# A change to a kernel

A Trainium2 kernel in raw Bass. Each change is traced through the code before it is run; then its result is given, and at the end why.

## The inputs

From the reference program:

~~~python
D_MODEL = 1024
BATCH = 1
SEQ = 256
DEPTH = 1
HEAD_DIM = 128
HEADS_PER_GROUP = 4
ATTN_GROUPS = ((128, 1), (512, 4), (2048, 16))
N_ATTN_GROUPS = len(ATTN_GROUPS)
ATTN_HEADS = HEADS_PER_GROUP * N_ATTN_GROUPS
ATTN_QK_WIDTH = ATTN_HEADS * HEAD_DIM
ATTN_OUT_WIDTH = HEADS_PER_GROUP * HEAD_DIM
BLOCK = 128
ROPE_THETA = 500000.0
ROPE_DIM = HEAD_DIM // 4
SSM_WIDTH = 512
SSM_GROUP = 16
SSM_GROUPS = SSM_WIDTH // SSM_GROUP
SSM_STATE = 64
DT_MIN = 0.001
DT_MAX = 0.1
D_FF = -(-8 * D_MODEL // (3 * 256)) * 256
PLE_DIM = 256
EPS = 1e-6
IN_WIDTH = 3 * ATTN_QK_WIDTH + SSM_WIDTH + 2 * D_MODEL
DEPTH_2 = 2
GRID_W = 64
CTX_LEN = 256
N_MIXERS = 4
Q_BLOCK = 128
ROPE_THETA_2 = 10000.0
NORM_EPS = 1e-6
CONV_WIDTH = 31
CONV_PAD = CONV_WIDTH // 2
GQA_HEADS = 16
GQA_KV_HEADS = 4
GQA_GROUP = GQA_HEADS // GQA_KV_HEADS
GQA_HEAD_DIM = D_MODEL // GQA_HEADS
POOL_WINDOWS = (2, 4, 8, 16)
POOL_GROUP = D_MODEL // len(POOL_WINDOWS)
MLA_HEADS = 16
MLA_NOPE = 64
MLA_V = 64
def setup_inputs(seed=0):
    out = dict(first_inputs(seed))
    for name, value in second_inputs(seed + 1).items():
        if name != "x":
            out[name + "_2"] = value
    return out
def setup_inputs(seed=0):
    import zlib
    import numpy as np
    out = dict(_drawn_inputs(seed))
    spreads = {}
    factors = {'g_mix': 3.822,
     'a_re': 8.0,
     'a_im': 3.353,
     'log_dt': 3.443,
     'b_re': 4.783,
     'b_im': 4.719,
     'c_re': 4.659,
     'c_im': 4.687,
     'ctx_2': 4.027,
     'norm1_g_2': 5.177,
     'conv_b_dw_2': 8.0,
     'conv_ln_g_2': 5.015,
     'conv_ln_b_2': 8.0,
     'gqa_q_norm_2': 8.0,
     'gqa_k_norm_2': 8.0}
    for name, (base, spread) in spreads.items():
        noise = np.random.default_rng([zlib.crc32(name.encode()), seed]).standard_normal(out[name].shape)
        drawn = base * np.exp(spread * noise) if base else spread * noise
        out[name] = __import__('jax').numpy.asarray(drawn.astype(out[name].dtype))
    for name, factor in factors.items():
        out[name] = (out[name] * factor).astype(out[name].dtype)
    return out
~~~

## The kernel

This version passes the check below. Parts that the changes do not touch are left out, as marked.

~~~python
from contextlib import ExitStack
import numpy as np
import concourse.bass as bass
from concourse import mybir
ALU = mybir.AluOpType
ACT = mybir.ActivationFunctionType
F32 = mybir.dt.float32
F32R = mybir.dt.float32r
I32 = mybir.dt.int32
AX_X = mybir.AxisListType.X
P = 128
TR = 8
D = 1024
KD = D // P
T1 = 256
HD = 128
NHG = 4
# ... lines 18 to 36 left out
PHASES = [("in", 28), ("attnproj", 2), ("glu", 4), ("out", 4), ("ffn", 22), ("down", 11), ("ple", 5),
          ("pw1", 8), ("pw2", 4), ("ff1a", 16), ("ff2a", 16), ("qkv", 6), ("wo", 4), ("ff1b", 16), ("ff2b", 16)]
FIRST = {}
_b = 0
for _name, _n in PHASES:
    FIRST[_name] = _b
# ... lines 43 to 45 left out
U0, Q0, K0, V0, GATE0 = 0, 2, 8, 14, 20
MODS = 48
HALVES = 48
class Pos:
    def __init__(self, b, l, i=0):
        self.b, self.l, self.q, self.k, self.h = b + 4 * i, l + 4 * i, b // 4 + i, b % 4, l // 2 + 2 * i
        self.least = l
def each_block(eng, phase, body, roll=True):
    b0, n = FIRST[phase], COUNT[phase]
    l = 0
    while l < n:
        if roll and l >= 4 and (b0 + l) % 4 == 0 and n - l >= 8:
            quads = (n - l - 1) // 4
            with eng.Fori(0, quads) as i:
                for k in range(4):
                    body(Pos(b0 + l + k, l + k, i))
            l += 4 * quads
        else:
            body(Pos(b0 + l, l))
            l += 1
CONV_DVE = [0, 2, 4, 5, 6]
# ... lines 67 to 72 stand in the diff
          ("bmod", 96), ("qn", 1), ("kn", 1), ("dskip", 4), ("lr", 16), ("li", 16), ("ldt", 16), ("cc", 16)]
CW = sum(w for _, w in CONSTS)
def program(nc, I, out):
    ctx = ExitStack()
    with ctx:
        def sb(name, shape, dt=F32):
            return ctx.enter_context(nc.sbuf_tensor(name, shape, dt))
        def sem(name):
            return ctx.enter_context(nc.semaphore(name))
        raw = sb("raw", [P, RAW, BLK])
        whi = sb("whi", [P, 2, BLK], F32R)
        wlo = sb("wlo", [P, 2, BLK], F32R)
        ahi = sb("ahi", [P, 4096], F32R)
        alo = sb("alo", [P, 4096], F32R)
        X = sb("X", [P, 2, KD, T1])
        cst = sb("cst", [P, CW])
        C = {}
        at = 0
        for name, w in CONSTS:
            C[name] = cst[:, at:at + w]
            at += w
# ... lines 94 to 100 left out
        modrow = rstd[:, :].rearrange("p (r w) -> p r w", r=2)
        A = sb("A", [P, 22016])
        def area(start, n):
            return A[:, start:start + n]
# ... lines 105 to 128 left out
        modraw = area(o, 2048).rearrange("p (r w) -> p r w", r=2); o += 2048
# ... lines 130 to 136 left out
        rotb = msk[0:32, 1152:1664].rearrange("p (a t) -> p a t", a=2)
        powers = msk[:, 1664:1920].rearrange("p (n s j) -> p n s j", n=8, s=2)
        mix = area(0, 2048)
        glus = area(2048, 1024)
        glut = area(3072, 1024)
        hid1 = area(0, DFF // P * T1)
        sg1 = area(6144, 1024).rearrange("p (r w) -> p r w", r=2)
        tg1 = area(7168, 1024).rearrange("p (r w) -> p r w", r=2)
        pin = area(8192, 512)
        plep = area(6144, 2048)
        hid = area(0, 32 * 512)
        rl = area(16384, 1024).rearrange("p (r w) -> p r w", r=2)
        UPW = T1 + 30
        upad = area(0, 16 * UPW).rearrange("p (c s t) -> p c s t", c=KD, s=2)
        cacc = area(16 * UPW, 4096).rearrange("p (c s t) -> p c s t", c=KD, s=2)
        SB2 = 16 * UPW + 4096
        wdw = area(SB2, KD * 31).rearrange("p (c j) -> p c j", c=KD)
        sgc = area(SB2 + 248, 1024).rearrange("p (r w) -> p r w", r=2)
        ctp = area(SB2 + 248 + 1024, 1024).rearrange("p (r w) -> p r w", r=2)
        mean_s = area(SB2 + 2296, 512)
# ... lines 157 to 162 stand in the diff
        gtab = area(17408, 512).rearrange("p (s t) -> p s t", s=2)
        gt1 = area(4608, 1024).rearrange("p (r w) -> p r w", r=2)
        gt2 = area(5632, 1024).rearrange("p (r w) -> p r w", r=2)
        gsq = area(6656, 3072)
        pg = area(9728, 2048).rearrange("p (r a w) -> p r a w", r=2, a=2)
        ptg = area(11776, 2048).rearrange("p (r w) -> p r w", r=2)
        pb = [ctx.enter_context(nc.psum_tensor(f"bank{n}", [P, 512], F32)) for n in range(8)]
        landed = [sem(f"raw_landed{n}") for n in range(RAW)]
        whi_ready = sem("whi_ready")
# ... lines 172 to 177 stand in the diff
        mod_ready = sem("mod_ready")
        x_landed = sem("x_landed")
        cst_landed = sem("cst_landed")
        ssm_landed = sem("ssm_landed")
        mask_landed = sem("mask_landed")
        pos_landed = sem("pos_landed")
        ctx_landed = sem("ctx_landed")
        p_landed = sem("p_landed")
        dw_landed = sem("dw_landed")
        gtab_landed = sem("gtab_landed")
        out_stored = sem("out_stored")
        sq_ready = sem("sq_ready")
        sq_used = sem("sq_used")
        std_ready = sem("std_ready")
        rstd_ready = sem("rstd_ready")
        n_ready = sem("n_ready")
        nhi_ready = sem("nhi_ready")
        nlo_ready = sem("nlo_ready")
        evac = {name: sem("evac_" + name) for name, _ in PHASES}
        dch = sem("dve_chain")
# ... lines 198 to 282 left out
        def source(phase, p):
            l, odd = p.l, p.least % 2
            if phase == "in":
                return cols(I["w_in"], in_col(l), 256)
            if phase == "attnproj":
                return cols(I["w_attn_proj"], 512 * l, 512, 4)
            if phase == "glu":
                return cols(I["w_glu_b" if odd else "w_glu_a"], 512 * p.h, 512, 4)
            if phase == "out":
                return cols(I["w_out"], 256 * l, 256)
            if phase == "ffn":
                return cols(I["w_ffn_up" if odd else "w_ffn_gate"], 256 * p.h, 256)
            if phase == "down":
                return rows(I["w_ffn_down"], 2 * l)
            if phase == "ple":
                return rows(I["w_ple_proj"], 0) if p.least == 0 else cols(I["w_ple_gate"], 256 * (l - 1), 256)
            if phase == "pw1":
                return cols(I["pw1"], (D if odd else 0) + 256 * p.h, 256)
            if phase == "pw2":
                return cols(I["pw2"], 256 * l, 256)
            if phase in ("ff1a", "ff1b"):
                return cols(I["w_ff1"][int(phase == "ff1b")], 256 * l, 256)
            if phase in ("ff2a", "ff2b"):
                return rows(I["w_ff2"][int(phase == "ff2b")], 2 * l)
            if phase == "qkv":
                return cols(I["w_qkv"], D + 256 * l if p.least < 2 else 256 * (l - 2), 256)
            return cols(I["w_o"], 256 * l, 256)
        @block.sync
        def _(sync):
            def load(phase, p):
                if p.b is not None and (p.least >= 4 or FIRST[phase] >= 4):
                    sync.wait_ge(wlo_ready, p.b - 3)
                src = source(phase, p)
# ... lines 316 to 327 stand in the diff
                    for l in range(28):
                        load(name, Pos(l, l))
                        if 2 <= l < 26:
                            load_mod(0, 2 * (l - 2))
                            load_mod(0, 2 * (l - 2) + 1)
                        if l == 4:
                            sync.dma_start(msk[:, 0:1152], I["masks"]).then_inc(mask_landed, 16)
                    continue
                if name == "out":
                    sync.wait_ge(s_used, TR)
                    sync.wait_ge(roped, 12)
                    sync.wait_ge(y_done, NTILE)
# ... lines 340 to 351 stand in the diff
                sync.dma_start(out[:, 2 * u:2 * u + 2, :], X[:, 0, 2 * u:2 * u + 2, :]).then_inc(out_stored, 16)
            sync.wait_ge(out_stored, 64)
        NU = [4, 4, 4, 8, 8, 8, 4]
        NBASE = [sum(NU[:r]) for r in range(8)]
        SQ_AT = [0, 8704, 8704, 14336, 0, 0, 0]
        NB_AT = [4096, 10752, 10752, 16384, 4096, 4096, 4096]
        def unit(t, r, u):
            return t[:, 0, 2 * u:2 * u + 2, :] if NU[r] == 4 else t[:, :, u, :]
        def ring(at, u):
            return area(at + 512 * (u % 4), 512).rearrange("p (a t) -> p a t", a=2)
        def flat(at, u):
            return area(at + 512 * (u % 4), 512)
        def squares(act, r, waits):
            for u in range(NU[r]):
                for s, v in waits(u):
                    act.wait_ge(s, v)
                if u >= 4:
                    act.wait_ge(sq_used, NBASE[r] + u - 3)
                act.activation(ring(SQ_AT[r], u), unit(X, r, u), ACT.Square).then_inc(sq_ready, 1)
        def sums(pe, r):
            for u in range(NU[r]):
                pe.wait_ge(sq_ready, NBASE[r] + u + 1)
                s = flat(SQ_AT[r], u)
                if NU[r] == 4:
                    pe.matmul(pb[7][:, 0:256], C["ones"], s[:, 0:256], start=(u == 0), stop=False)
                    mm = pe.matmul(pb[7][:, 0:256], C["ones"], s[:, 256:512], start=False, stop=(u == 3))
                else:
                    mm = pe.matmul(pb[7][:, :], C["ones"], s, start=(u == 0), stop=(u == 7))
                mm.then_inc(sq_used, 1)
        def std(act, r):
            w = 256 if NU[r] == 4 else 512
            act.wait_ge(sq_used, NBASE[r + 1])
            act.activation(rstd[:, 0:w], pb[7][:, 0:w], ACT.Sqrt, scale=1.0 / D, bias=epsb).then_inc(std_ready, 1)
# ... lines 385 to 388 left out
        def lo_parts(pool, r):
            for u in range(NU[r]):
                pool.wait_ge(nhi_ready, NBASE[r] - 4 * (r > 2) + u + 1)
                pool.tensor_tensor(alo[:, 512 * u:512 * u + 512], flat(NB_AT[r], u),
                                   ahi[:, 512 * u:512 * u + 512].bitcast(F32), ALU.subtract).then_inc(nlo_ready, 1)
        def wait_norm(pe, r, kc=None):
            n = NU[r] if kc is None else (kc // 2 + 1 if NU[r] == 4 else kc + 1)
            pe.wait_ge(nlo_ready, NBASE[r] - 4 * (r > 2) + n)
        epsb = stat[:, 60:61]
        @block.scalar
        def _(act):
# ... lines 400 to 413 left out
            act.dma_start(cst[:, :], I["consts"]).then_inc(cst_landed, 16)
            act.dma_start(crw, I["ct"]).then_inc(ssm_landed, 16)
            act.dma_start(bl, I["bl"]).then_inc(ssm_landed, 16)
            act.dma_start(posw[:, 0, :].bitcast(I32), I["pos"]).then_inc(pos_landed, 16)
# ... lines 418 to 447 left out
            def attention_out(n):
                c0 = 2048 + 256 * (n // 2) + 128 * (n % 2)
                act.wait_ge(o_done, n + 1)
                act.activation(ahi[:, c0:c0 + 128], pb[6][:, 0:128], ACT.Copy).then_inc(ohi_ready, 1)
            def attention_early(n):
                if 0 <= n - 4 < TR:
                    attention_out(n - 4)
                if 0 <= n - 1 < TR:
                    attention_exp(n - 1)
            def attention_late(n):
                if 0 <= n - 2 < TR:
                    attention_pt(n - 2)
            def gelu(c):
                act.wait_ge(ysum_ready, c + 1)
                act.activation(u_s[:, c, :], u_s[:, c, :], ACT.Gelu_apprx_tanh).then_inc(gelu_ready, 1)
            def yhi(c):
                act.wait_ge(gelu_ready, c + 1)
                act.activation(ahi[:, 3072 + 256 * c:3328 + 256 * c], u_s[:, c, :], ACT.Copy).then_inc(yhi_ready, 1)
            def mod_rows(layer, m):
                n = 6 * layer + m
# ... lines 468 to 474 stand in the diff
                if l % 4 == 2 and l > 2:
                    mod_rows(0, (l - 6) // 4)
                attention_early(l - GATE0)
                ahead(p)
                bank = pb[l % 2][:, :].rearrange("p (a t) -> p a t", a=2)
                act.wait_ge(block_done, p.b + 1)
                if l < Q0:
                    act.activation(u_s[:, 2 * l:2 * l + 2, :], bank, ACT.Copy).then_inc(evac["in"], 1)
                elif l < K0:
                    act.activation(q_s[:, 2 * (l - Q0):2 * (l - Q0) + 2, :], bank, ACT.Copy).then_inc(evac["in"], 1)
                elif l < V0:
                    act.activation(k_s[:, 2 * (l - K0):2 * (l - K0) + 2, :], bank, ACT.Copy).then_inc(evac["in"], 1)
                elif l < GATE0:
                    if l == V0:
                        act.wait_ge(ct_ready, 1)
                    act.activation(v_s[:, :, 256 * (l - V0):256 * (l - V0) + 256], bank, ACT.Copy)\
                       .then_inc(evac["in"], 1)
                else:
                    if l == GATE0:
                        act.wait_ge(y_done, NTILE)
                    act.activation(gates[:, 2 * (l - GATE0):2 * (l - GATE0) + 2, :], bank, ACT.Tanh, scale=0.5)\
# ... lines 496 to 506 left out
            each_block(act, "attnproj", ahead)
            ph[0] = "glu"
            for l in range(4):
                p = Pos(FIRST["glu"] + l, l)
# ... lines 511 to 525 left out
            each_block(act, "out", ahead)
# ... lines 527 to 537 left out
            each_block(act, "ffn", act_ffn)
# ... lines 539 to 547 left out
            for l in (-2, -1):
                act.wait_ge(evac["ffn"], 2 * (l + 3))
                hidden_hi(l, FIRST["down"], 11, 512, hid1, 2048, l)
            def act_down(p):
                hidden_hi(p.l, FIRST["down"], 11, 512, hid1, 2048, p.least)
                ahead(p)
            act.wait_ge(evac["ffn"], 22)
            each_block(act, "down", act_down, roll=False)
# ... lines 556 to 562 left out
            for l in range(5):
                p = Pos(FIRST["ple"] + l, l)
# ... lines 565 to 576 left out
            act.dma_start(wdw, I["w_dw"]).then_inc(dw_landed, 16)
            hi_parts(act, 3)
            ph[0] = "pw1"
# ... lines 580 to 595 left out
                    if j == 0:
                        act.wait_ge(dw_landed, 16)
                        act.wait_ge(pad_ready, 1)
                        act.wait_ge(u_ready, c + 1)
                        act.activation(cacc[:, c, :, :], src, ACT.Identity, bias=C["convb"][:, c:c + 1],
                                       scale=wdw[:, c, 0:1]).then_inc(conv_init, 1)
                        continue
                    n = 30 * CONV_POOL.index(c) + j - 1
                    if n >= 2:
                        act.wait_ge(cp_used, n - 1)
                    act.activation(ctp[:, n % 2, :].rearrange("p (s t) -> p s t", s=2), src, ACT.Copy,
                                   scale=wdw[:, c, j:j + 1]).then_inc(cp_ready, 1)
            def act_pw1(p):
                ahead(p)
                if p.least % 2:
                    act.wait_ge(block_done, p.b + 1)
                    for m in range(2):
                        n = p.l - 1 + m
                        if n >= 2:
                            act.wait_ge(u_ready, n - 1)
# ... lines 616 to 627 stand in the diff
            for u in range(KD):
                act.wait_ge(cen_ready, u + 1)
                if u >= 4:
                    act.wait_ge(vsum_done, u - 3)
                act.activation(csq[:, u % 4, :], cacc[:, u, :, :].rearrange("p s t -> p (s t)"), ACT.Square)\
                   .then_inc(vsq_ready, 1)
            act.wait_ge(vsum_done, KD)
            act.activation(rstd[:, :], pb[6][:, :], ACT.Sqrt, scale=1.0 / D, bias=epsb).then_inc(lstd_ready, 1)
            for u in range(KD):
                act.wait_ge(lnx_ready, u + 1)
                act.activation(csq[:, u % 4, :], cacc[:, u, :, :].rearrange("p s t -> p (s t)"), ACT.Sigmoid)\
                   .then_inc(lns_ready, 1)
                if u >= 1:
                    v = u - 1
                    act.wait_ge(lny_ready, v + 1)
                    act.activation(ahi[:, 512 * v:512 * v + 512], cacc[:, v, :, :].rearrange("p s t -> p (s t)"),
                                   ACT.Copy).then_inc(lnhi_ready, 1)
            act.wait_ge(lny_ready, KD)
            act.activation(ahi[:, 512 * 7:4096], cacc[:, 7, :, :].rearrange("p s t -> p (s t)"),
                           ACT.Copy).then_inc(lnhi_ready, 1)
            mod_rows(1, 4)
            mod_rows(1, 5)
            ph[0] = "pw2"
            each_block(act, "pw2", ahead)
# ... lines 652 to 667 left out
            squares(act, 4, lambda u: [(evac["pw2"], u + 1)])
# ... lines 669 to 671 left out
            each_block(act, "ff1a", relus)
            def down2(name, hbase, w, u_at):
                ph[0] = name
                act.wait_ge(block_done, FIRST[name])
                base = FIRST[name]
# ... lines 677 to 683 left out
                each_block(act, name, body, roll=False)
# ... lines 685 to 689 left out
            for l in range(6):
                p = Pos(FIRST["qkv"] + l, l)
# ... lines 692 to 742 left out
            each_block(act, "wo", ahead)
# ... lines 744 to 747 left out
            each_block(act, "ff1b", relus)
            down2("ff2b", 32, 512, 2048)
        @block.vector
        def _(dve):
# ... lines 752 to 845 left out
            dve.wait_ge(nlo_ready, 4)
# ... lines 847 to 902 left out
                    i = dve.scalar_tensor_tensor(sm[:, 384 * kt:384 * kt + 384], pb[4 + kt][:, 0:384],
                                                 HD ** -0.5, mk, ALU.mult, ALU.add)
                i.then_inc(s_used, 1)
                dve.wait_ge(s_used, n + 1)
                link(dve.reduce_max(stat[:, 24:25], sm[:, 0:w], AX_X))
                dve.tensor_scalar(stat[:, n:n + 1], stat[:, 24:25], -1.0, None, ALU.mult).then_inc(nmax_ready, 1)
            def attention_scale(n):
                w = 384 if n % 2 == 0 else 768
                dve.wait_ge(exp_done, n + 1)
                link(dve.reciprocal(stat[:, 25:26], stat[:, 8 + n:9 + n]))
                dve.tensor_scalar(pr[:, n % 2, 0:w], pr[:, n % 2, 0:w], stat[:, 25:26], None, ALU.mult)\
                   .then_inc(pn_ready, 1)
            def attention_lo(n):
                c0 = 2048 + 256 * (n // 2) + 128 * (n % 2)
                dve.wait_ge(ohi_ready, n + 1)
                dve.tensor_tensor(alo[:, c0:c0 + 128], pb[6][:, 0:128], ahi[:, c0:c0 + 128].bitcast(F32),
                                  ALU.subtract).then_inc(olo_ready, 1)
            def attention(n):
                if 0 <= n - 4 < TR:
                    attention_lo(n - 4)
# ... lines 923 to 929 stand in the diff
                           (C["bmod"][:, MODS * layer:MODS * layer + MODS],)][0]
# ... lines 931 to 937 stand in the diff
                if Q0 <= l - 1 < V0:
                    rotate(l - 1 - Q0)
                attention(l - GATE0)
                ahead(Pos(l, l))
                if l in (9, 13, 17, 21):
                    ssm_out((l - 9) // 4)
                if 3 <= l < 3 + NTILE:
# ... lines 945 to 951 stand in the diff
                dve.wait_ge(block_done, p.b + 1)
                dve.wait_ge(gate_ready, 8)
                for s in range(2):
                    i = dve.tensor_tensor(mix[:, 1024 * p.l + 512 * s:1024 * p.l + 512 * s + 512],
                                          pb[2 * p.l + s][:, :],
                                          area(GATES, 4096)[:, 1024 * p.l + 512 * s:1024 * p.l + 512 * s + 512],
                                          ALU.mult)
                i.then_inc(evac["attnproj"], 1)
            each_block(dve, "attnproj", dve_attnproj)
            ph[0] = "glu"
            for l in range(4):
                p = Pos(FIRST["glu"] + l, l)
                ahead(p)
                if l % 2 == 0:
                    continue
                j = l // 2
                dve.wait_ge(gsig_ready, j + 1)
                for s in range(2):
                    i = dve.tensor_tensor(glut[:, 512 * s:512 * s + 512], glus[:, 512 * s:512 * s + 512],
                                          pb[4 + s][:, :], ALU.mult)
# ... lines 972 to 981 left out
            def add_to_x(name, p, bank):
                dve.wait_ge(block_done, p.b + 1)
                xu = X[:, 0, 2 * p.l:2 * p.l + 2, :]
                dve.tensor_tensor(xu, xu, bank[:, :].rearrange("p (a t) -> p a t", a=2), ALU.add)\
                   .then_inc(evac[name], 1)
                ahead(p)
            each_block(dve, "out", lambda p: add_to_x("out", p, pb[p.l]))
# ... lines 989 to 1002 left out
            each_block(dve, "ffn", dve_ffn)
            ph[0] = "down"
            each_block(dve, "down", ahead, roll=False)
            dve.wait_ge(block_done, FIRST["ple"])
# ... lines 1007 to 1017 left out
            for l in range(5):
                p = Pos(FIRST["ple"] + l, l)
# ... lines 1020 to 1029 left out
            def modulate_amul(layer, s, g):
                sc = mods[:, layer, 8 * s:8 * s + 8, :]
                gb = g.unsqueeze(2).broadcast_to([P, 8, 2])
                link(dve.scalar_tensor_tensor(amul[:, :, :], sc, 1.0, gb, ALU.add, ALU.mult))
            def norm_mod(r, layer, shift, g):
                modulate_amul(layer, shift + 1, g)
# ... lines 1036 to 1038 left out
                for u in range(NU[r]):
                    nb = ring(NB_AT[r], u)
                    if u >= 4:
                        dve.wait_ge(nlo_ready, nb0 + u - 3)
                    if NU[r] == 8:
                        link(dve.tensor_tensor(nb, X[:, :, u, :], rs, ALU.mult))
                        for s in range(2):
                            i = dve.tensor_scalar(nb[:, s, :], nb[:, s, :], amul[:, u, s:s + 1],
                                                  mods[:, layer, 8 * shift + u, s:s + 1], ALU.mult, ALU.add)
                    else:
                        link(dve.tensor_tensor(nb, X[:, 0, 2 * u:2 * u + 2, :],
                                               rstd[:, 0:256].unsqueeze(1).broadcast_to([P, 2, T1]), ALU.mult))
                        for a in range(2):
                            c = 2 * u + a
                            i = dve.tensor_scalar(nb[:, a, :], nb[:, a, :], amul[:, c, 0:1],
                                                  mods[:, layer, 8 * shift + c, 0:1], ALU.mult, ALU.add)
                    i.then_inc(n_ready, 1)
            norm_mod(3, 0, 0, C["g1"][:, 0:8])
            ph[0] = "pw1"
# ... lines 1058 to 1084 left out
            each_block(dve, "pw1", dve_pw1, roll=False)
            convolve(None, 1000)
            dve.wait_ge(msum_done, 1)
            link(dve.tensor_scalar(mean_s, pb[6][:, :], 1.0 / D, None, ALU.mult))
# ... lines 1089 to 1091 left out
            dve.wait_ge(lstd_ready, 1)
            link(dve.reciprocal(rstd[:, :], rstd[:, :]))
            for u in range(KD):
                cu = cacc[:, u, :, :].rearrange("p s t -> p (s t)")
                link(dve.tensor_tensor(cu, cu, rstd[:, :], ALU.mult))
                dve.tensor_scalar(cu, cu, C["lng"][:, u:u + 1], C["lnb"][:, u:u + 1], ALU.mult, ALU.add)\
                   .then_inc(lnx_ready, 1)
                if u >= 1:
                    v = u - 1
                    cv = cacc[:, v, :, :].rearrange("p s t -> p (s t)")
                    dve.wait_ge(lns_ready, v + 1)
                    dve.tensor_tensor(cv, cv, csq[:, v % 4, :], ALU.mult).then_inc(lny_ready, 1)
            cv = cacc[:, 7, :, :].rearrange("p s t -> p (s t)")
            dve.wait_ge(lns_ready, 8)
            dve.tensor_tensor(cv, cv, csq[:, 3, :], ALU.mult).then_inc(lny_ready, 1)
            def gated_add(layer, gate, c, s, src):
                xs = X[:, s, c, :]
                return dve.scalar_tensor_tensor(xs, src, mods[:, layer, 8 * gate + c, s:s + 1], xs,
                                                ALU.mult, ALU.add)
            ph[0] = "pw2"
# ... lines 1112 to 1119 stand in the diff
                    i.then_inc(evac["pw2"], 1)
                ahead(p)
            norm_mod(4, 0, 3, C["g2"][:, 0:8])
            ph[0] = "ff1a"
            def squares_ff(p):
                ahead(p)
            each_block(dve, "ff1a", squares_ff)
            ph[0] = "ff2a"
            each_block(dve, "ff2a", ahead)
            dve.wait_ge(block_done, FIRST["qkv"])
            for c in range(8):
                for s in range(2):
                    i = gated_add(0, 5, c, s, pb[c][:, 256 * s:256 * s + 256])
                i.then_inc(evac["ff2a"], 1)
            norm_mod(5, 1, 0, C["g1"][:, 8:16])
            ph[0] = "qkv"
            for l in range(6):
                ahead(Pos(FIRST["qkv"] + l, l))
            dve.wait_ge(gtab_landed, 16)
            for n in range(6):
# ... lines 1140 to 1189 left out
            for l in range(4):
                p = Pos(FIRST["wo"] + l, l)
# ... lines 1192 to 1198 left out
            each_block(dve, "ff1b", squares_ff)
            ph[0] = "ff2b"
            each_block(dve, "ff2b", ahead)
# ... lines 1202 to 1315 left out
        def _(pe):
# ... lines 1317 to 1323 left out
            def feature_block(p, kn, outs, at, t, chunk_wait=None):
                pe.wait_ge(wlo_ready, p.b + 1)
                (wh, wl), w = tiles(p, kn)
                for m in range(w // P):
                    for c in range(kn):
                        if chunk_wait and m == 0:
                            chunk_wait(c)
                        mm = three(outs(m), wh[:, c, P * m:P * m + P], wl[:, c, P * m:P * m + P],
                                   ahi[:, at + t * c:at + t * c + t], alo[:, at + t * c:at + t * c + t],
                                   c == 0, c == kn - 1)
                mm.then_inc(block_done, 1)
            def token_block(p, t, na):
                pe.wait_ge(wlo_ready, p.b + 1)
                (wh, wl), _ = tiles(p, KD)
                for a in range(na):
                    for c in range(KD):
                        x0 = t * c + P * a
                        bank = pb[(p.l % 2 if na == 2 else 2 + a // 2)]
                        mm = three(bank[:, 256 * (a % 2):256 * (a % 2) + 256], ahi[:, x0:x0 + P], alo[:, x0:x0 + P],
                                   wh[:, c, :], wl[:, c, :], c == 0, c == KD - 1)
                mm.then_inc(block_done, 1)
            def row_block(p, base, at, t, last, bank0=0):
                pe.wait_ge(wlo_ready, p.b + 1)
                (wh, wl), _ = tiles(p, 2)
                s = at + 2 * t * (p.least % 4)
                per = 512 // t
                for c in range(2):
                    for m in range(8):
                        o_ = pb[bank0 + m // per][:, t * (m % per):t * (m % per) + t]
                        mm = three(o_, wh[:, c, P * m:P * m + P], wl[:, c, P * m:P * m + P],
                                   ahi[:, s + t * c:s + t * c + t], alo[:, s + t * c:s + t * c + t],
                                   p.least == 0 and c == 0 and m % per == 0, last and c == 1,
                                   skip_group_check=True)
                mm.then_inc(block_done, 1)
# ... lines 1358 to 1378 stand in the diff
            sums(pe, 0)
            def ssm_bu(j):
                r = 32 * (j % 4)
                if j == 0:
                    pe.wait_ge(ssm_landed, 32)
                    pe.wait_ge(evac["in"], 2)
                if j >= 1:
                    pe.wait_ge(bu_used, j)
                for s in range(2):
                    mm = pe.matmul(half(2, s), bl[r:r + 32, j // 4, s, :], u_s[r:r + 32, j // 4, :],
                                   start=True, stop=True)
                mm.then_inc(bu_done, 1)
            def ssm_y(j):
                r, c = 32 * (j % 4), j // 4
                if j == 0:
                    pe.wait_ge(ct_ready, 1)
                if c >= 1:
                    pe.wait_ge(ysum_ready, c)
                pe.wait_ge(h_ready, j + 1)
                for s in range(2):
                    mm = pe.matmul(pb[6][r:r + 32, 256 * (c % 2):256 * (c % 2) + 256], ct[:, s, j, :],
                                   h_s[:, j % 2, s, :], start=(s == 0), stop=(s == 1))
                mm.then_inc(y_done, 1)
# ... lines 1402 to 1408 left out
            def scores(n):
# ... lines 1410 to 1414 left out
                for kt in range(1 + qt):
                    for g in range(NG):
                        mm = pe.matmul(pb[4 + kt][:, P * g:P * g + P], q_s[:, NHG * g + h, P * qt:P * qt + P],
                                       k_s[:, NHG * g + h, P * kt:P * kt + P], start=True, stop=True)
                mm.then_inc(s_done, 1)
            def turn_probs(n):
# ... lines 1421 to 1423 left out
                for kt in range(1 + n % 2):
                    for g in range(NG):
                        x0 = 384 * kt + P * g
                        mm = pe.transpose(pb[2 + kt][:, P * g:P * g + P], pr[:, n % 2, x0:x0 + P], C["ident"])
                mm.then_inc(pt_done, 1)
            def weigh(n):
# ... lines 1430 to 1436 left out
                for kt in range(1 + qt):
                    for g in range(NG):
                        mm = pe.matmul(pb[6][:, 0:128], v_s[:, kt, P * (NHG * g + h):P * (NHG * g + h) + P],
                                       pt[:, 384 * kt + P * g:384 * kt + P * g + P],
                                       start=(kt == 0 and g == 0), stop=(kt == qt and g == NG - 1))
                mm.then_inc(o_done, 1)
# ... lines 1443 to 1449 left out
            for l in range(28):
                p = Pos(l, l)
# ... lines 1452 to 1458 left out
                if 2 <= l < 26:
                    if l == 2:
                        pe.wait_ge(ct_ready, 1)
                    if l % 4 == 2 and l > 2:
                        mod_turn(0, (l - 6) // 4)
                    mod_piece(0, 2 * (l - 2))
                    mod_piece(0, 2 * (l - 2) + 1)
                if l == 26:
                    mod_turn(0, 5)
# ... lines 1468 to 1477 left out
            for l in range(2):
                feature_block(Pos(FIRST["attnproj"] + l, l), 4, lambda m: half(2 * l + m // 2, m % 2), 2048, T1)
            pe.wait_ge(ylo_ready, 4)
            pe.wait_ge(mod_ready, 1)
            for l in range(4):
                if l == 2:
                    pe.wait_ge(evac["glu"], 2)
                feature_block(Pos(FIRST["glu"] + l, l), 4, lambda m: half(4 + 2 * (l % 2) + m // 2, m % 2), 3072, T1)
            pe.wait_ge(evac["attnproj"], 2)
            for l in range(4):
                feature_block(Pos(FIRST["out"] + l, l), KD, lambda m: half(l, m), 0, T1,
# ... lines 1489 to 1495 left out
            each_block(pe, "ffn", pe_ffn)
            pe.wait_ge(evac["ffn"], 22)
            for l in range(11):
                pe.wait_ge(hlo_ready, l + 1)
                row_block(Pos(FIRST["down"] + l, l), 0, 2048, T1, l == 10)
            pe.wait_ge(plo_ready, 1)
            for l in range(5):
                p = Pos(FIRST["ple"] + l, l)
                if l == 0:
                    feature_block(p, 2, lambda m: half(4 + m // 2, m % 2), 3584, T1)
                else:
                    feature_block(p, KD, lambda m: half(l - 1, m), 0, T1,
                                  (lambda c: pe.wait_ge(xlo_ready, c // 2 + 1)) if l == 1 else None)
            pe.wait_ge(plep_ready, 1)
            sums(pe, 2)
            pe.wait_ge(std_ready, 3)
            sums(pe, 3)
            for l in range(8):
                p = Pos(FIRST["pw1"] + l, l)
                if l >= 4:
                    pe.wait_ge(u_ready, 2 * ((l - 4) // 2 + 1))
                feature_block(p, KD, lambda m: pb[2 * p.k + m][:, :], 0, 512,
                              (lambda c: wait_norm(pe, 3, c)) if l == 0 else None)
            pieces = list(range(HALVES))
            def mod_pieces(most):
                while pieces and most > 0:
                    t = pieces.pop(0)
                    most -= 1
# ... lines 1524 to 1538 stand in the diff
                elif c in CONV_POOL:
                    pe.wait_ge(cp_used, 30 * (CONV_POOL.index(c) + 1))
                else:
                    pe.wait_ge(conv_out, CONV_PE.index(c) + 1)
                mm = pe.matmul(pb[6][:, :], C["ones"], cacc[:, c, :, :], start=(i == 0), stop=(i == KD - 1))
            mm.then_inc(msum_done, 1)
            for u in range(KD):
                pe.wait_ge(vsq_ready, u + 1)
                pe.matmul(pb[6][:, :], C["ones"], csq[:, u % 4, :], start=(u == 0), stop=(u == KD - 1))\
                  .then_inc(vsum_done, 1)
                mod_pieces(1)
# ... lines 1550 to 1557 stand in the diff
            pe.wait_ge(evac["pw2"], 8)
            sums(pe, 4)
            def pe_ff1(p, one, r):
                if p.least >= 4:
                    pe.wait_ge(relu_ready, 32 + p.l - 3 if one else 2 * p.l - 6)
                feature_block(p, KD, (lambda m: half(p.k, m)) if one else (lambda m: pb[2 * p.k + m][:, :]), 0,
                              T1 if one else 512, (lambda c: wait_norm(pe, r, c)) if p.least == 0 else None)
            each_block(pe, "ff1a", lambda p: pe_ff1(p, False, 4))
            pe.wait_ge(relu_ready, 32)
            def pe_ff2(p, name, n, at, t):
                pe.wait_ge(hlo_ready, n + 1 + p.l)
                row_block(p, 0, at, t, p.least == COUNT[name] - 1)
            each_block(pe, "ff2a", lambda p: pe_ff2(p, "ff2a", 11, 0, 512))
            pe.wait_ge(evac["ff2a"], 8)
            sums(pe, 5)
            for l in range(6):
                p = Pos(FIRST["qkv"] + l, l)
                if l == 0:
                    feature_block(p, KD, lambda m: pb[m][:, :], 0, 512, lambda c: wait_norm(pe, 5, c))
                elif l == 1:
                    token_block(p, 512, 4)
                else:
                    pe.wait_ge(wlo_ready, p.b + 1)
                    (wh, wl), _ = tiles(p, KD)
                    for m in range(2):
                        for c in range(KD):
                            mm = three(half(2 + l, m), wh[:, c, P * m:P * m + P], wl[:, c, P * m:P * m + P],
                                       ahi[:, 512 * c:512 * c + 256], alo[:, 512 * c:512 * c + 256],
                                       c == 0, c == KD - 1)
                    mm.then_inc(block_done, 1)
# ... lines 1588 to 1601 left out
            def gscores(h):
# ... lines 1603 to 1608 left out
                for qt in range(2):
                    mm = pe.matmul(pb[2 * (h % 2) + qt][:, :], qg[l0:l0 + 64, c, P * qt:P * qt + P],
                                   kg[l0:l0 + 64, kh // 2, :], start=True, stop=True)
                mm.then_inc(s_done, 1)
            def gturn(h):
# ... lines 1614 to 1616 left out
                for qt in range(2):
                    for kt in range(4):
                        x0 = 256 * (kt % 2) + P * qt
                        mm = pe.transpose(pb[4 + kt // 2][:, x0:x0 + P], pg[:, h % 2, qt, P * kt:P * kt + P],
                                          C["ident"])
                mm.then_inc(pt_done, 1)
            def gweigh(h):
# ... lines 1624 to 1628 left out
                for kt in range(4):
                    mm = pe.matmul(pb[6 + h % 2][l0:l0 + 64, 0:256], vg[:, kt, 64 * kh:64 * kh + 64],
                                   ptg[:, h % 2, 256 * kt:256 * kt + 256], start=(kt == 0), stop=(kt == 3))
                mm.then_inc(o_done, 1)
# ... lines 1633 to 1640 left out
            for l in range(4):
                feature_block(Pos(FIRST["wo"] + l, l), KD, lambda m: half(l, m), 0, T1)
            sums(pe, 6)
            each_block(pe, "ff1b", lambda p: pe_ff1(p, True, 6))
            pe.wait_ge(relu_ready, 48)
            each_block(pe, "ff2b", lambda p: pe_ff2(p, "ff2b", 27, 2048, 256))
# ... lines 1647 to 1671 left out
def kernel(**a):
# ... lines 1673 to 1706 left out
    wqkv = np.concatenate([wq[:, :D].reshape(D, 2, 2, 4, 64).transpose(0, 1, 3, 2, 4).reshape(D, D), wq[:, D:]], axis=1)
    wo = a["gqa_w_o_2"][0].reshape(2, 2, 4, 64, D).transpose(0, 2, 1, 3, 4).reshape(D, D)
    arrays = dict(
# ... lines 1710 to 1715 left out
        pw1=a["conv_w_pw1_2"][0], pw2=a["conv_w_pw2_2"][0], w_qkv=wqkv, w_o=wo,
        w_mod=a["w_mod_2"], w_ff1=a["w_ff1_2"], w_ff2=a["w_ff2_2"])
# ... lines 1718 to 1727 left out
    return np.ascontiguousarray(got.transpose(2, 1, 0)).reshape(1, T1, D)
~~~

## The check

Each version is built for the chip and then run in the instruction-level simulator with its race detector on. The run must end, and the outputs must be finite and agree with the reference within bounds. A version can fail by a data race, a semaphore race, a deadlock, NaN or inf, wrong values, a read of memory that it has not written, or a refusal by the build. The simulator fills memory that was never written with NaN and refuses most reads of bytes that still belong to an earlier tile.

## Change 1, to the kernel above

~~~diff
--- before.py
+++ after.py
@@ -67,6 +67,7 @@
 CONV_POOL = [1, 3]
 CONV_PE = [7]
 TAPS = 31
+PRE, EV, LNP = 12, 4, 21
 CONV_ORDER = [0, 2, 1, 4, 3, 5, 7, 6]
 CONSTS = [("ident", 128), ("ones", 128), ("halves", 128), ("rotg", 128), ("invf", 1),
           ("gmix", 8), ("gffn", 8), ("gfinal", 8), ("convb", 8), ("lng", 8), ("lnb", 8), ("g1", 16), ("g2", 16),
@@ -157,6 +158,7 @@
         csq = area(SB2 + 2808, 2048).rearrange("p (r w) -> p r w", r=4)
         diag = area(14336, 1024).rearrange("p (r w) -> p r w", r=8)
         assert SB2 + 2808 + 2048 <= 14336
+        modraw1 = area(15872, 6144).rearrange("p (r w) -> p r w", r=6)
         qg = area(0, 2048).rearrange("p (c t) -> p c t", c=8)
         kg = area(2048, 1024).rearrange("p (c t) -> p c t", c=2)
         vg = area(3072, 1024).rearrange("p (a w) -> p a w", a=4)
@@ -172,6 +174,7 @@
         wlo_ready = sem("wlo_ready")
         block_done = sem("block_done")
         modraw_landed = [sem(f"modraw_landed{n}") for n in range(2)]
+        modraw1_landed = [sem(f"modraw1_landed{n}") for n in range(6)]
         modraw_used = sem("modraw_used")
         modrow_ready = sem("modrow_ready")
         mod_turned = sem("mod_turned")
@@ -316,12 +319,13 @@
                 dst = raw[:, p.k, :].rearrange("p (c m) -> p c m", c=src.shape[1])
                 sync.dma_start(dst, src).then_inc(landed[p.k], 16)
             def load_mod(layer, t):
-                g = layer * HALVES + t
-                if g >= 2:
-                    sync.wait_ge(modraw_used, g - 1)
+                ring_, landed_ = (modraw1, modraw1_landed) if layer else (modraw, modraw_landed)
+                n = len(landed_)
+                if t >= n:
+                    sync.wait_ge(modraw_used, layer * HALVES + t - n + 1)
                 m, c = divmod(t, KD)
-                sync.dma_start(modraw[:, t % 2, :], I["w_mod"][layer][P * c:P * c + P, D * m:D * m + D])\
-                    .then_inc(modraw_landed[t % 2], 16)
+                sync.dma_start(ring_[:, t % n, :], I["w_mod"][layer][P * c:P * c + P, D * m:D * m + D])\
+                    .then_inc(landed_[t % n], 16)
             sync.dma_start(X[:, 0, :, :], I["x"]).then_inc(x_landed, 16)
             for name, _ in PHASES:
                 if name == "in":
@@ -340,12 +344,21 @@
                     sync.dma_start(X[:, 1, :, :], I["ctx"]).then_inc(ctx_landed, 16)
                     sync.wait_ge(o_done, TR)
                     sync.dma_start(pin, I["p"]).then_inc(p_landed, 16)
-                each_block(sync, name, lambda p: load(name, p))
+                if name == "pw1":
+                    for l in range(8):
+                        load(name, Pos(FIRST[name] + l, l))
+                        if l == 4:
+                            sync.wait_ge(nlo_ready, 16)
+                        if l >= 4:
+                            load_mod(1, l - 4)
+                    load_mod(1, 4)
+                    load_mod(1, 5)
+                else:
+                    each_block(sync, name, lambda p: load(name, p))
                 if name == "pw2":
-                    for t in range(HALVES):
+                    for t in range(6, HALVES):
                         load_mod(1, t)
-                if name == "pw2":
-                    sync.wait_ge(nlo_ready, 16)
+                    sync.wait_ge(modraw_used, 2 * HALVES)
                     sync.dma_start(gtab, I["gtab"]).then_inc(gtab_landed, 16)
             for u in range(4):
                 sync.wait_ge(evac["ff2b"], 2 * (u + 1))
@@ -468,7 +481,7 @@
                 act.wait_ge(modraw_used, HALVES * layer + KD * (m + 1))
                 if m >= 2:
                     act.wait_ge(mod_turned, n - 1)
-                bank = pb[5] if layer == 1 and m % 2 else pb[7]
+                bank = pb[2 + m % 2] if layer else pb[7]
                 act.activation(modrow[:, m % 2, :], bank[:, 0:256], ACT.Copy).then_inc(modrow_ready, 1)
             for l in range(28):
                 p = Pos(l, l)
@@ -616,12 +629,13 @@
                         act.activation(sgc[:, m, :], pb[2 * p.k + m][:, :], ACT.Sigmoid).then_inc(sig_ready, 1)
                 products(p, 7)
             each_block(act, "pw1", act_pw1, roll=False)
+            mod_rows(1, 0)
             for i in range(len(CONV_PE) * TAPS):
                 diagonal(i)
                 products(None, 1)
             products(None, 6)
             convolved(0)
-            for m in range(4):
+            for m in range(1, 4):
                 products(None, 5)
                 mod_rows(1, m)
             products(None, 1000)
@@ -923,7 +937,7 @@
                 if 0 <= n - 1 < TR:
                     attention_max(n - 1)
                     attention_scale(n - 1)
-            def store_mods(layer, sums_):
+            def store_mods(layer):
                 dve.wait_ge(mod_turned, 6 * layer + 6)
                 for n in range(2):
                     own = [t.rearrange("p (m g n) -> p m g n", m=6, n=2)[:, :, :, n] for t in
@@ -931,7 +945,7 @@
                     i = dve.tensor_tensor(
                         mods[:, layer, :, :].rearrange("p (a n) s -> p a n s", n=2)[:, :, n, :]
                         .rearrange("p (m g) s -> p m g s", m=6),
-                        sums_.rearrange("p (m n g s) -> p m n g s", m=6, n=2, g=4)[:, :, n, :, :],
+                        pb[7][:, 256:352].rearrange("p (m n g s) -> p m n g s", m=6, n=2, g=4)[:, :, n, :, :],
                         own.unsqueeze(3).broadcast_to([P, 6, 4, 2]), ALU.add)
                 i.then_inc(mod_ready, 1)
             for l in range(28):
@@ -945,7 +959,7 @@
                     ssm_in(l - 3)
             for n in range(8, TR + 4):
                 attention(n)
-            store_mods(0, pb[7][:, 256:352])
+            store_mods(0)
             ph[0] = "attnproj"
             def dve_attnproj(p):
                 ahead(p)
@@ -1112,8 +1126,8 @@
             for l in range(4):
                 p = Pos(FIRST["pw2"] + l, l)
                 dve.wait_ge(block_done, p.b + 1)
-                if l == 1:
-                    store_mods(1, pb[4][:, 0:96])
+                if l == 2:
+                    store_mods(1)
                 for m in range(2):
                     for s in range(2):
                         i = gated_add(0, 2, 2 * l + m, s, pb[2 * p.k + m][:, 256 * s:256 * s + 256])
@@ -1358,21 +1372,23 @@
             def half(bank, m):
                 return pb[bank][:, 256 * m:256 * m + 256]
             def mod_piece(layer, t):
-                g, (m, c) = layer * HALVES + t, divmod(t, KD)
-                bank = pb[5] if layer == 1 and m % 2 else pb[7]
+                m, c = divmod(t, KD)
+                bank = pb[2 + m % 2] if layer else pb[7]
+                ring_, landed_ = (modraw1, modraw1_landed) if layer else (modraw, modraw_landed)
+                r, k = divmod(t, len(landed_))
                 if c == 0 and m >= 1 + layer:
                     pe.wait_ge(modrow_ready, 6 * layer + m - layer)
-                pe.wait_ge(modraw_landed[g % 2], 16 * (g // 2 + 1))
+                pe.wait_ge(landed_[k], 16 * (r + 1))
                 for n in range(4):
                     mm = pe.matmul(bank[32 * n:32 * n + 32, 0:256], scc[:, 2 * c:2 * c + 32],
-                                   modraw[:, g % 2, 256 * n:256 * n + 256], start=(c == 0), stop=(c == KD - 1))
+                                   ring_[:, k, 256 * n:256 * n + 256], start=(c == 0), stop=(c == KD - 1))
                 mm.then_inc(modraw_used, 1)
             def mod_turn(layer, m):
                 pe.wait_ge(modrow_ready, 6 * layer + m + 1)
                 pick = C["ident"].rearrange("p (g w) -> p g w", g=4)[:, :, 0:2]
                 for n in range(2):
-                    x0 = 256 * (1 - layer) + 16 * m + 8 * n
-                    mm = pe.matmul(pb[4 if layer else 7][:, x0:x0 + 8], modrow[:, m % 2, P * n:P * n + P], pick,
+                    x0 = 256 + 16 * m + 8 * n
+                    mm = pe.matmul(pb[7][:, x0:x0 + 8], modrow[:, m % 2, P * n:P * n + P], pick,
                                    start=True, stop=True)
                 mm.then_inc(mod_turned, 1)
             pe.wait_ge(cst_landed, 16)
@@ -1524,15 +1540,16 @@
                     mod_piece(1, t)
                     if t % KD == 5 and t > KD:
                         mod_turn(1, t // KD - 1)
+            mod_pieces(PRE)
             pe.wait_ge(u_ready, KD)
             for i in range(len(CONV_PE) * TAPS):
                 n, j = divmod(i, TAPS)
                 pe.wait_ge(diag_ready, i + 1)
                 pe.matmul(pb[n][:, :], diag[:, i % 8, :], upad[:, CONV_PE[n], :, j:j + T1],
                           start=(j == 0), stop=(j == TAPS - 1)).then_inc(tap_done, 1)
-                if i % 8 == 7:
+                if i % EV == EV - 1:
                     mod_pieces(1)
-            mod_pieces(33)
+            mod_pieces(LNP)
             for i, c in enumerate(CONV_ORDER):
                 if c in CONV_DVE:
                     pe.wait_ge(conv_dve, CONV_DVE.index(c) + 1)
@@ -1550,8 +1567,9 @@
             mod_pieces(HALVES)
             for l in range(4):
                 p = Pos(FIRST["pw2"] + l, l)
-                if l == 2:
+                if l == 1:
                     mod_turn(1, 5)
+                if l == 3:
                     pe.wait_ge(mod_ready, 2)
                 feature_block(p, KD, lambda m: pb[2 * p.k + m][:, :], 0, 512,
                               (lambda c: pe.wait_ge(lnlo_ready, c + 1)) if l == 0 else None)
~~~

### Trace

1. Hunks in order.
- Constants PRE=12, EV=4, LNP=21.
- `modraw1` = A[15872:22016], six slots of 1024.
- Six semaphores `modraw1_landed`.
- `load_mod` picks ring and semaphores by layer.
- The sync queue loads layer-1 pieces 0..5 during pw1 (after `nlo_ready` 16) and 6..47 after the pw2 weights. gtab now waits `modraw_used` 96.
- ACT `mod_rows` layer 1 reads bank 2 + m%2. `mod_rows(1, 0)` moves to just after pw1, and the later loop is `range(1, 4)`.
- `store_mods` always reads pb[7][:, 256:352], at l == 2 of pw2.
- PE `mod_piece`/`mod_turn` use banks 2/3 and 7.
- PE runs 12 pieces before `u_ready` KD, one per 4 taps, then 21.
- In pw2, `mod_turn(1, 5)` comes at l == 1 and the wait on `mod_ready` 2 at l == 3.

2. Bounds and overlap of `modraw1`. 15872 + 6144 = 22016, exactly A's width. Slot 0 is 15872..16896, over slot 3 of the round-3 squares ring (14336..16384) and slot 0 of the NB ring (16384..18432). The first load follows `sync.wait_ge(nlo_ready, 16)`. Round 3 ends at NBASE[3] - 4 + 8 = 12 - 4 + 8 = 16, so every lo part has read its NB slot, and each lo part waited for its hi part. The squares were read by PE before `std`, which precedes the normalisation. `diag` ends at 15360 and csq below 14336. The ring stands clear of both.

3. gtab is A[17408:17920], inside slot 1 (16896..17920). Its DMA waits `modraw_used` 2*48 = 96, so every piece has been read. That wait closes the overlap.

4. Ring arithmetic. t=6 waits `modraw_used` 48 + 6 - 6 + 1 = 49, which is piece 0 consumed, and slot 0 is free. t=47 waits 90, which is piece 41, the previous user of slot 5. PE for t=6 waits `landed_[0]` ≥ 32, and for t=47 (r=7, k=5) ≥ 128. One load per slot is in flight, so the counts agree.

5. Does the sync queue block itself? Load pw1 l=4, then `nlo_ready` 16: norm 3 stands before pw1 on DVE and on ACT (`hi_parts(act, 3)`), and needs no block past l=4. The pw2 loads wait at most `wlo_ready` 87 - 3 = 84, reached by pw1's last block. Piece 6 is therefore issued, and no cycle appears here.

6. Banks 2 and 3 during the 12 early pieces. FIRST["pw1"] = 28+2+4+4+22+11+5 = 76, so k = l%4, and l=5 leaves its gates in banks 2/3, which ACT's sigmoid reads. PE has waited only `u_ready` 4 by l=6, and u 5 and 6 belong to l=4,5. The other possible link is `wlo_ready` for block 83. If `ahead` at l=6 prepares that block on ACT, it follows the l=5 sigmoids in ACT's strict FIFO, and PE's wait for block 83 carries the order. The body of `ahead` is left out, so this stays a possible race, unproven. DVE's value operands at l=4,6 lie in banks 0,1,4,5, untouched.

7. Layer-1 handshake, early part.
- PE issues t=0..11. m=0 and 1 need no `modrow_ready` because `m >= 1 + layer` is false.
- ACT's `mod_rows(1, 0)` waits `modraw_used` 48 + 8 = 56, met by t=7. `modrow_ready` becomes 7 (six from layer 0).
- No turn occurs in t=0..11: t=5 fails `t > KD`.
- Nothing blocks.

8. Taps. There are 31 taps and `i % 4 == 3` holds at i = 3,7,11,15,19,23,27, so 7 pieces, t=12..18. At t=13, `mod_turn(1, 0)` waits `modrow_ready` 7, already there. t=16 (m=2, c=0) waits 6+2-1 = 7, which is met.

9. `mod_pieces(LNP)`: 21 pieces, t=19..39.
- t=21: turn 1 waits 8. ACT's `mod_rows(1, 1)` needs `modraw_used` 64 (t=15), met.
- t=24 waits 8.
- t=29: turn 2 waits 9. `mod_rows(1, 2)` needs used 72 (t=23) and turned 7, met.
- t=32 waits 9.
- t=37: turn 3 waits 10. `mod_rows(1, 3)` needs used 80 (t=31) and turned 8 (turn 1 at t=21), met.

After this, 12 + 7 + 21 = 40 pieces are done and `modrow_ready` can reach 10.

10. Variance loop on PE: for u = 0..7, wait `vsq_ready`, matmul with `vsum_done` +1, then `mod_pieces(1)`. That pops t = 40 + u. t=40 (m=5, c=0) waits 6+5-1 = 10, met. At u=5, t=45: 45 % 8 = 5 and 45 > 8, so `mod_turn(1, 45 // 8 - 1)` = `mod_turn(1, 4)` waits `modrow_ready` ≥ 6+4+1 = 11. Who supplies the eleventh?

11. ACT supplies it in `mod_rows(1, 4)`. That call is printed after the whole normalisation: the squares loop, `act.wait_ge(vsum_done, KD)`, the Sqrt, the Sigmoid loop and the last `lnhi_ready`. ACT is in order. At that moment PE has issued the vsum matmuls u=0..5, so `vsum_done` is 6. ACT can do squares 6 and 7 (they need 3 and 4), then stops at `vsum_done` ≥ 8. PE cannot issue u=6 until the turn's wait passes. PE waits on ACT and ACT on PE.

12. Is there another source of the increment? Between `products(None, 1000)` and the `cen_ready` loop the printed lines are contiguous, and the loop before holds m = 1..3 only. `modrow_ready` is incremented by `mod_rows`, with totals 6 + 1 + 3 = 10. On PE the stretch from the taps to the end of the variance loop is also contiguous, so the count of 40 stands. In the earlier version the counts were 3 + 33 = 36, so the loop popped t=36..43 and t=45 came after it, under `mod_pieces(HALVES)`, when ACT could proceed. The new split moves turn 4 into the loop.

13. Remaining places, briefly. `mod_turn(1, 5)` at pw2 l=1 waits 12 before block 1 overwrites banks 2/3, so the last row copy is safe. `store_mods` at l=2 reads bank 7 before PE's l=3 block, which waits `mod_ready` 2. DVE's l=1 evacuation does not depend on the turn. These hold, but are never reached.

14. Weighing. The cycle of steps 10 and 11 rests on printed lines and fixed counts, and holds on every schedule. The bank 2/3 race of step 6 is only possible and probably closed by `ahead`. The forecast is a hang in the layer-norm variance loop: PE at `modrow_ready` 11, ACT at `vsum_done` 8.

Verdict before the run: it deadlocks (chance of passing: 3 in 100).

### Result

The version deadlocked.

~~~text
DeadlockException: Deadlock detected!
simulate(): machine quiescent with 76 timeline(s) still parked — deadlock:
  core 0 I-10119: parked on SemWait { wait: SyncWait { sync_type: semaphore, id: 116, ant_name: Some("modrow_ready"), wait_mode: sem_ge_imm, wait_value: Some(11), wait_reg: None }, receive_overhead_ns: 29 }
  core 0 I-1590: parked on SemWait { wait: SyncWait { sync_type: semaphore, id: 210, ant_name: Some("var_sum_done"), wait_mode: sem_ge_imm, wait_value: Some(8), wait_reg: None }, receive_overhead_ns: 8 }
[cut]
~~~

## Trying a fix

Steps 10 and 11 found it: `modrow_ready` 11 is PE's wait for turn 4; `var_sum_done` 8, likely `vsum_done`, is ACT's before the Sqrt. The message is cut. Row 4 must be copied before the variance loop; its 40 pieces are already issued there, so LNP can stay.

~~~diff
--- before.py
+++ after.py
@@ -640,4 +640,5 @@
                 mod_rows(1, m)
             products(None, 1000)
+            mod_rows(1, 4)
             for u in range(KD):
                 act.wait_ge(cen_ready, u + 1)
@@ -660,5 +661,4 @@
             act.activation(ahi[:, 512 * 7:4096], cacc[:, 7, :, :].rearrange("p s t -> p (s t)"),
                            ACT.Copy).then_inc(lnhi_ready, 1)
-            mod_rows(1, 4)
             mod_rows(1, 5)
             ph[0] = "pw2"
~~~

The moved call waits `modraw_used` 88 and `mod_turned` 9, both supplied before PE's variance loop, and raises `modrow_ready` to 11. `modrow` is `rstd`, so the copy must be read before the Sqrt overwrites it: turn 4 precedes vsum matmuls 6 and 7, and the Sqrt waits for `vsum_done` 8. Row 5 still follows the normalisation. The main remaining risk is step 6's possible race on banks 2 and 3, or a fault in pw2 never yet reached. Chance of passing: 83 in 100.

The patched version passed the check.

The run confirms that `mod_rows(1, 4)` in its new place ends the deadlock, in the simulator only. The patch cures the fault. PE's sums already followed the LNP pieces, so the patch keeps the change's piece counts and only places a row copy ahead of ACT's squares.

"Row 4 must be copied before the variance loop" is too strong: by count, LNP of at most 18 puts t = 45 after the loop. With LNP at 21, by the printed waits, ACT could also copy row 4 after its squares, before its wait for `vsum_done` KD. "its 40 pieces" counts five rows; row 4 has t = 32..39.

## Why change 1 failed

A wait in one in-order queue must not need an increment that another in-order queue issues behind a wait on the first one's later work. That comes from the code's waits and from the Trainium skill's PSUM and TensorE pages: ScalarE is strict FIFO and MATMULs keep program order. Before the change, the fifth turn fell under `mod_pieces(HALVES)`, behind every sum. A chip would hang too (not run).

The trace in hindsight. The forecast was right, and the deciding steps 10 to 12 hold. One remark in step 13 is false: DVE's l = 1 evacuation waits for `block_done` of block 1, which PE issues after `mod_turn(1, 5)`, so it does stand behind the turn in queue order, though it uses none of the turn's data. This is harmless, because ACT's `mod_rows` calls need nothing from that evacuation.

Step 6 rests on the left-out `ahead`, and step 5 on norm code that is partly left out. The patched version keeps the same early pieces in banks 2 and 3 and met no race in the simulator, which says nothing about the chip.

To carry over. When a change alters how many work items run before a loop that carries a conditional wait, recount which item now falls inside the loop, and check that the increment it needs is not queued on another engine behind a wait for work that stands after the item in its own queue.
